# A change to a kernel

A Trainium2 kernel in raw Bass. Each change is traced through the code before it is run; then its result is given, and at the end why.

## The inputs

From the reference program:

~~~python
D_MODEL = 1024
BATCH = 1
SEQ = 256
DEPTH = 2
N_META = 16
D_MIX = D_MODEL
POOL_WIDTH = D_MIX // 4
POOL_WINDOWS = (2, 4, 8, 16)
POOL_GROUP = POOL_WIDTH // len(POOL_WINDOWS)
CONV_WIDTH = D_MIX // 4
CONV_K = 3
GLA_WIDTH = D_MIX // 2
GLA_HEADS = 4
GLA_DV = GLA_WIDTH // GLA_HEADS
GLA_DK = GLA_DV // 2
GLA_KW = GLA_HEADS * GLA_DK
GLA_GATE_RANK = 16
GLA_TAU = 16.0
GLA_CHUNK = 64
D_FF = 2816
FFN_RESID = 0.5
EPS = 1e-6
PROJ_SIZES = (POOL_WIDTH, CONV_WIDTH, CONV_WIDTH, CONV_WIDTH, GLA_KW, GLA_KW, GLA_WIDTH, GLA_GATE_RANK, GLA_WIDTH)
D_PROJ = sum(PROJ_SIZES)
kernel_name = 'hymba_pool_conv_gla_macaron_block'
_drawn_inputs = setup_inputs
def setup_inputs(seed: int = 0) -> dict:
    key = jax.random.key(seed)
    ks = jax.random.split(key, 22)
    f32 = jnp.float32
    nrm = lambda k, shape, s: jax.random.normal(k, shape, f32) * s
    gain = lambda k, shape: 1.0 + 0.02 * jax.random.normal(k, shape, f32)
    return {
        'x': nrm(ks[0], (BATCH, SEQ, D_MODEL), 1.0),
        'meta': nrm(ks[1], (N_META, D_MODEL), 1.0),
        'ffn1_pre': gain(ks[2], (DEPTH, D_MODEL)),
        'ffn1_post': gain(ks[3], (DEPTH, D_MODEL)),
        'ffn1_wg': nrm(ks[4], (DEPTH, D_MODEL, D_FF), D_MODEL ** -0.5),
        'ffn1_wu': nrm(ks[5], (DEPTH, D_MODEL, D_FF), D_MODEL ** -0.5),
        'ffn1_wd': nrm(ks[6], (DEPTH, D_FF, D_MODEL), D_FF ** -0.5),
        'mix_pre': gain(ks[7], (DEPTH, D_MODEL)),
        'mix_post': gain(ks[8], (DEPTH, D_MODEL)),
        'w_in': nrm(ks[9], (DEPTH, D_MODEL, D_PROJ), D_MODEL ** -0.5),
        'pool_w': nrm(ks[10], (DEPTH, len(POOL_WINDOWS), POOL_GROUP, POOL_GROUP), POOL_GROUP ** -0.5),
        'pool_scale': gain(ks[11], (DEPTH, POOL_WIDTH)),
        'conv_w': nrm(ks[12], (DEPTH, CONV_K, CONV_WIDTH), CONV_K ** -0.5),
        'gla_w2': nrm(ks[13], (DEPTH, GLA_GATE_RANK, GLA_KW), GLA_GATE_RANK ** -0.5),
        'gla_b2': nrm(ks[14], (DEPTH, GLA_KW), 0.01),
        'gla_norm': gain(ks[15], (DEPTH, GLA_WIDTH)),
        'w_out': nrm(ks[16], (DEPTH, D_MIX, D_MODEL), D_MIX ** -0.5),
        'ffn2_pre': gain(ks[17], (DEPTH, D_MODEL)),
        'ffn2_post': gain(ks[18], (DEPTH, D_MODEL)),
        'ffn2_wg': nrm(ks[19], (DEPTH, D_MODEL, D_FF), D_MODEL ** -0.5),
        'ffn2_wu': nrm(ks[20], (DEPTH, D_MODEL, D_FF), D_MODEL ** -0.5),
        'ffn2_wd': nrm(ks[21], (DEPTH, D_FF, D_MODEL), D_FF ** -0.5),
    }
def setup_inputs(seed=0):
    import zlib
    import numpy as np
    out = dict(_drawn_inputs(seed))
    spreads = {}
    factors = {'ffn1_post': 3.232,
     'mix_post': 2.691,
     'pool_scale': 12.181,
     'gla_b2': 8.0,
     'gla_norm': 13.593,
     'ffn2_pre': 4.072,
     'ffn2_post': 16.417}
    for name, (base, spread) in spreads.items():
        noise = np.random.default_rng([zlib.crc32(name.encode()), seed]).standard_normal(out[name].shape)
        drawn = base * np.exp(spread * noise) if base else spread * noise
        out[name] = __import__('jax').numpy.asarray(drawn.astype(out[name].dtype))
    for name, factor in factors.items():
        out[name] = (out[name] * factor).astype(out[name].dtype)
    return out
~~~

## The kernel

This version passes the check below. Parts that the changes do not touch are left out, as marked.

~~~python
from contextlib import ExitStack
import numpy as np
import concourse.bass as bass
from concourse import mybir
ALU = mybir.AluOpType
ACT = mybir.ActivationFunctionType
F32 = mybir.dt.float32
F32R = mybir.dt.float32r
I32 = mybir.dt.int32
U32 = mybir.dt.uint32
P = 128
NMETA = 16
D = 1024
KT = D // P
# ... lines 15 to 19 left out
RING = 4
UNIT = 2048
DOWN_K = (6, 6, 5, 5)
LAST_K = (4, 4, 4, 4, 4, 2)
# ... lines 24 to 27 left out
ORDER = (0, 1, 4, 5, 6, 7, 2, 3)
# ... lines 29 to 45 left out
        at = P + (g // 2) * T
        c[(g % 2) * 64:(g % 2) * 64 + 64, at:at + T] = 1.0 / np.minimum(t + 1, w)
    s, t = np.arange(P)[:, None] % 32, np.arange(32)[None, :]
    at = P + 2 * T
# ... lines 50 to 54 left out
def trunk(nc, x, meta, ffn1_pre, ffn1_post, ffn1_wg, ffn1_wu, ffn1_wd, mix_pre, mix_post, w_in,
# ... lines 56 to 58 left out
    T = SEQ + NMETA
    DEPTH = w_in.shape[0]
    TAIL = T - 2 * P
    FFN_UNITS = 2 * GROUPS + 4 * len(DOWN_K)
    phases = []
    u0 = 0
# ... lines 65 to 75 left out
    def weights(ph):
        wg, wu, wd = (ffn1_wg, ffn1_wu, ffn1_wd) if ph["kind"] == "ffn1" else (ffn2_wg, ffn2_wu, ffn2_wd)
        tiled = lambda w: w[ph["layer"]].rearrange("(k p) n -> p k n", p=P)
        return tiled(wg), tiled(wu), tiled(wd)
    ctx = ExitStack()
    with ctx:
        def sb(name, shape, dt=F32):
            return ctx.enter_context(nc.sbuf_tensor(name, shape, dt))
        def sem(name):
            return ctx.enter_context(nc.semaphore(name))
        h = sb("h", [P, KT, T])
        x_hi = sb("x_hi", [P, KT, T], F32R)
        x_lo = sb("x_lo", [P, KT, T], F32R)
# ... lines 89 to 92 left out
        raw = sb("raw", [P, RING, UNIT])
        w_hi = sb("w_hi", [P, RING, UNIT], F32R)
        w_lo = sb("w_lo", [P, RING, UNIT], F32R)
# ... lines 96 to 101 left out
        eps = sb("eps", [P, 1])
# ... lines 103 to 105 left out
        ident = cst[:, 0:P]
        inv_count = cst[:, P:P + 2 * T].rearrange("p (a t) -> p a t", a=2)
        r_mem = nc.dram_tensor("r_mem", [2 * DEPTH, 4, T // 4], F32, kind="Internal").ap()
# ... lines 109 to 111 left out
        mean4 = sb("mean4", [P, T // 4])
        root4 = sb("root4", [P, T // 4])
# ... lines 114 to 139 left out
        x_tok = place("x_tok", [P, 2, D])
        meta_tok = place("meta_tok", [NMETA, D])
# ... lines 142 to 175 left out
        ps = ctx.enter_context(nc.psum_tensor("ps", [P, 8, 512], F32))
        raw_in = [sem(f"raw_in{i}") for i in range(RING)]
        unit_hi = sem("unit_hi")
        unit_lo = sem("unit_lo")
        unit_used = sem("unit_used")
        ident_in = sem("ident_in")
        gain_in = sem("gain_in")
        par_in = sem("par_in")
# ... lines 184 to 196 stand in the diff
        staged = [sem(f"staged{i}") for i in range(4)]
        par_ready = sem("par_ready")
        h_ready = sem("h_ready")
        xh_ready = sem("xh_ready")
        xl_ready = sem("xl_ready")
        sq_ready = sem("sq_ready")
        ss_pre = sem("ss_pre")
        pre_root = sem("pre_root")
        pre_inv = sem("pre_inv")
        pre_bc = sem("pre_bc")
        r_stored = sem("r_stored")
# ... lines 208 to 214 left out
        r_post_out = sem("r_post_out")
# ... lines 216 to 287 left out
        for name, _, per in rows:
# ... lines 289 to 295 left out
        def load_rows(eng, name, src, per, landed):
            r0 = C[name][0]
            if name == "conv_w":
                by_tile = src.rearrange("l j (a p) -> (l j a) p", p=P)
            else:
                by_tile = src.rearrange("l (a p) -> (l a) p", p=P)
            eng.dma_start(par_rows[r0:r0 + DEPTH * per, :], by_tile).then_inc(landed, 16)
        def f32(ap):
            return ap.bitcast(F32)
        def quarters(x_, t0):
            return x_[:, t0:T].rearrange("p (j t) -> p j t", j=4)
        def squares(blk, pair):
            if phases[blk]["kind"] == "mix":
                return sq_odd if pair % 2 else dec[:, pair // 2]
            return sq_all[:, 2 * pair:2 * pair + 2]
        def spread(ph_t0, n):
# ... lines 312 to 317 stand in the diff
            return x_lo if ph["kind"] == "mix" else up_lo
        def spread_post(ph_t0):
            return ps[:, 2:6, 0:(T - ph_t0) // 4]
        POST = {"ffn1": "ffn1_post", "mix": "mix_post", "ffn2": "ffn2_post"}
        PRE = {"ffn1": "ffn1_pre", "mix": "mix_pre", "ffn2": "ffn2_pre"}
# ... lines 323 to 334 left out
        @block.sync
        def _(sp):
            def load(slot, value, *copies):
                sp.wait_ge(unit_lo, value)
# ... lines 339 to 354 stand in the diff
            def constant_loads():
                sp.dma_start(cst[:, P:], consts[:, P:]).then_inc(masks_in, 16)
                for j in range(4):
                    sp.dma_start(w2[32 * j:32 * j + NMETA, :, :], gla_w2.rearrange("l r n -> r l n")).then_inc(mix_in, 16)
                for l in range(DEPTH):
                    sp.dma_start(w_glow[:, l * KT:(l + 1) * KT, :],
                                 w_in[l].rearrange("(k p) n -> p k n", p=P)[:, :, C_GLOW:C_GLOW + NMETA])\
                      .then_inc(glow_in, 16)
                sp.wait_ge(zeroed, 1)
                for g in range(2):
                    sp.dma_start(wp[g * 64:g * 64 + 64, :, :, g * 64:g * 64 + 64].rearrange("c l a d -> c (l a) d"),
                                 pool_w.rearrange("l (a g) c d -> g c (l a) d", g=2)[g]).then_inc(mix_in, 16)
            for ph in phases:
                u0, layer = ph["u0"], ph["layer"]
                if ph["kind"] != "mix":
                    wg, wu, wd = weights(ph)
                    def up_unit(j, value, cols):
                        slot = (u0 + j) % RING
                        dst = raw[:, slot].rearrange("p (s k n) -> p s k n", s=2, k=4)
                        ks = slice(4 * (j % 2), 4 * (j % 2) + 4)
# ... lines 375 to 386 left out
                    if ph["b"] == NB - 1:
                        for half in range(2):
                            k0, cols = 0, slice(half * 512, half * 512 + 512)
                            for j, nk in enumerate(LAST_K):
                                u = u0 + UP_UNITS + len(LAST_K) * half + j
                                dst = raw[:, u % RING, 0:nk * 512].rearrange("p (k n) -> p k n", k=nk)
# ... lines 393 to 396 left out
                            if half == 0:
                                sp.wait_ge(unit_used, u0 + UP_UNITS + RING)
# ... lines 399 to 401 left out
                    with sp.Fori(0, KT // 2) as i:
                        k0 = 0
                        for j, nk in enumerate(DOWN_K):
                            slot = (u0 + UP_UNITS + j) % RING
                            dst = raw[:, slot, 0:nk * 256].rearrange("p (k n) -> p k n", k=nk)
                            cols = bass.ds(i * 256, 256)
# ... lines 408 to 410 left out
                else:
                    wi = w_in[layer].rearrange("(k p) n -> p k n", p=P)
                    wo = w_out[layer].rearrange("(k p) n -> p k n", p=P)
                    def block_unit(j, w, k0, nk, c0, n):
                        slot = (u0 + j) % RING
                        dst = raw[:, slot, 0:nk * n].rearrange("p (k n) -> p k n", k=nk)
                        half = nk // 2
# ... lines 418 to 421 left out
                    for j, (_, c0) in enumerate(PROJ):
# ... lines 423 to 425 left out
            for n, (tt, half) in enumerate(((0, 0), (0, 1), (1, 0), (1, 1))):
                cols = slice(half * 512, half * 512 + 512)
                sp.wait_ge(staged[n], 1)
                sp.dma_start(out[0, tt * P:(tt + 1) * P, cols], out_tok[:, tt, cols]).then_inc(done_out, 16)
            sp.wait_ge(done_out, 64)
        @block.scalar
        def _(act):
            dummies = iter(range(tables.shape[1]))
            def load_table(function):
                n = next(dummies)
# ... lines 436 to 443 stand in the diff
            def high(slot, n, arrived, free):
                act.wait_ge(raw_in[slot], arrived)
                act.wait_ge(unit_used, free)
                act.activation(w_hi[:, slot, 0:n], raw[:, slot, 0:n], ACT.Copy).then_inc(unit_hi, 1)
            def high_unit(u, n):
                high(u % RING, n, 32 * (u // RING + 1), u + 1)
            def split_h(bnd, gain, layer, t0):
# ... lines 451 to 457 stand in the diff
                        act.wait_ge(out_mm, bnd)
                    act.activation(x_hi[:, kk, t0:T], h[:, kk, t0:T], ACT.Copy,
                                   scale=col(gain, layer, kk)).then_inc(xh_ready, 1)
                    act.activation(f[:, kk, t0:T], h[:, kk, t0:T], ACT.Square).then_inc(sq_ready, 1)
                act.activation(r_post_sb[:, t0:T], r_post[:, t0:T], ACT.Copy).then_inc(r_post_in_sb, 1)
            def pair_evac(blk, pair, bank, t0, sem_, count):
                src = ps[:, bank:bank + 2, 0:T - t0]
                mix = phases[blk]["kind"] == "mix"
                if pair < 3:
                    act.wait_ge(sem_, count)
                    dst = squares(blk, pair)
                    act.activation(dst[:, :, t0:T], src, ACT.Square).then_inc(sq_pair, 1)
                    act.activation(f[:, 2 * pair:2 * pair + 2, t0:T], src, ACT.Copy).then_inc(pair_out, 1)
                else:
                    if mix:
                        act.wait_ge(sq_used, phases[blk]["m"] + 1)
                    dst = squares(blk, 3)
                    act.wait_ge(tile_done, blk + 1)
                    act.activation(dst[:, 0, t0:T], src[:, 0], ACT.Square).then_inc(sq_pair, 1)
                    act.wait_ge(sem_, count)
                    act.activation(dst[:, 1, t0:T], src[:, 1], ACT.Square).then_inc(sq_pair, 1)
            def high_ahead(ph, t0):
                nx = phases[ph["b"] + 1]
                act.wait_ge(gains_ready, 1)
                for n, kk in enumerate(AHEAD):
                    act.activation(x_hi[:, n, t0:T], h[:, kk, t0:T], ACT.Copy,
                                   scale=col(PRE[nx["kind"]], nx["layer"], kk)).then_inc(old_hi, 1)
                act.wait_ge(pair_out, 4 * ph["b"] + 2)
                for n, kk in enumerate(AHEAD):
                    act.activation(x_hi[:, 2 + n, t0:T], f[:, kk, t0:T], ACT.Copy,
                                   scale=both(ph["b"], n)).then_inc(old_hi, 1)
# ... lines 489 to 534 stand in the diff
                    fi = ph["f"]
                    def group(parity, ua, i4, i32, idx, dst, first=False):
                        high(ua % RING, UNIT, i32 + 32 * (ua // RING + 1), i4 + (ua + 1))
                        if first:
                            load_table(ACT.Silu)
# ... lines 540 to 542 left out
                        high((ua + 1) % RING, UNIT, i32 + 32 * ((ua + 1) // RING + 1), i4 + (ua + 2))
                        act.wait_ge(hid_mul, idx)
                        act.activation(dst, up[:, parity, :, t0:T], ACT.Copy).then_inc(hid_hi_ready, 1)
                    group(0, u0 + RING, 0, 0, GROUPS * fi + 1, hid_hi[:, 0:2, t0:T], first=True)
                    with act.Fori(0, GROUPS // 2) as i:
                        for g in (1, 2):
                            group(g % 2, u0 + 2 * g + RING, i * 4, i * 32, i * 2 + (GROUPS * fi + g + 1),
                                  hid_hi[:, bass.ds(i * 4 + 2 * g, 2), t0:T])
                    d0 = u0 + UP_UNITS
                    if bnd == NB - 1:
# ... lines 553 to 555 left out
                        for tt in range(2):
                            act.wait_ge(tok_ms, tt + 1)
# ... lines 558 to 573 left out
                else:
# ... lines 575 to 577 left out
                    def decays(j):
                        act.wait_ge(dec_arg, JOBS * m + j + 1)
                        n = T if j < TAILED or j == JOBS - 1 else 2 * P
                        if j == 0:
                            act.activation(inv_dec[:, :, :], dec[:, 0], ACT.Exp, scale=-1.0 / TAU).then_inc(inv_exp, 1)
# ... lines 583 to 585 left out
                    def scores_out(j):
                        act.wait_ge(job_mm, JOBS * m + j + 1)
                        bank = job_bank(j)
                        if j < JOBS - 2:
                            bs = 2 * BASE << (j - 1)
                            hf = bs // 2
                            for o in range(0, P, bs):
                                src = ps[o:o + hf, bank:bank + 2, 0:4 * hf].rearrange("p r (g t) -> p r g t", g=4)
                                dst = s_all[o:o + hf, :, :, o + hf:o + bs].rearrange("p c (a r) t -> p r (c a) t", r=2)
# ... lines 595 to 702 left out
        def _(v_):
# ... lines 704 to 712 left out
            def low_unit(u, n):
                low(u % RING, n, u + 1)
            def tok(r, a, t0):
                return r[:, t0:T].unsqueeze(1).to_broadcast([P, a, T - t0])
            def new_h(bnd, post, pre, layer, layer_pre, t0):
                def low_x(n):
                    kk = ORDER[n]
                    v_.wait_ge(xh_ready, 8 * bnd + n + 1)
                    v_.scalar_tensor_tensor(x_lo[:, kk, t0:T], h[:, kk, t0:T], col(pre, layer_pre, kk),
                                            f32(x_hi[:, kk, t0:T]), ALU.mult, ALU.subtract).then_inc(xl_ready, 1)
# ... lines 723 to 759 left out
                if phases[bnd]["kind"] == "mix":
                    v_.wait_ge(pre_inv, bnd + 1)
                    v_.wait_ge(glow_mm, phases[bnd]["m"] + 1)
                    w4 = T // 4
                    v_.tensor_tensor(glow, ps[:, 5, 0:w4], root4[:, 0:w4], ALU.mult).then_inc(glow_out, 1)
                for n in range(6, KT):
                    low_x(n)
            def low_ahead(ph, t0):
                nx, lo = phases[ph["b"] + 1], lows(ph)
                for n, kk in enumerate(AHEAD):
                    v_.wait_ge(old_hi, 4 * ph["b"] + n + 1)
                    v_.scalar_tensor_tensor(lo[:, n, t0:T], h[:, kk, t0:T], col(PRE[nx["kind"]], nx["layer"], kk),
                                            f32(x_hi[:, n, t0:T]), ALU.mult, ALU.subtract).then_inc(old_lo, 1)
                for n, kk in enumerate(AHEAD):
                    v_.wait_ge(old_hi, 4 * ph["b"] + n + 3)
                    v_.scalar_tensor_tensor(lo[:, 2 + n, t0:T], f[:, kk, t0:T], both(ph["b"], n),
                                            f32(x_hi[:, 2 + n, t0:T]), ALU.mult, ALU.subtract).then_inc(old_lo, 1)
            def invert(root, count, done, t0):
                w4 = (T - t0) // 4
                v_.wait_ge(root, count)
                v_.reciprocal(root4[:, 0:w4], mean4[:, 0:w4]).then_inc(done, 1)
            def last_rows(u0):
# ... lines 782 to 784 left out
                def gained(tt, half):
                    cols = slice(half * 512, half * 512 + 512)
# ... lines 787 to 791 left out
                v_.wait_ge(unit_used, d0 + len(LAST_K) + RING)
# ... lines 793 to 797 left out
                for tt in range(2):
                    v_.wait_ge(tok_mm, tt + 1)
# ... lines 800 to 803 left out
                    v_.scalar_tensor_tensor(last_ms[:, tt, 0:1], moments[:, tt, 0:1], moments[:, tt, 0:1],
                                            moments[:, tt, 1:2], ALU.mult, ALU.add).then_inc(tok_ms, 1)
                    gained(tt, 1)
                    v_.wait_ge(tok_rms, tt + 1)
                    c = mark(v_.reciprocal(last_inv[:, tt, 0:1], last_rms[:, tt, 0:1]))
                    v_.wait_ge(dve, c)
                    for half in range(2):
                        cols = slice(half * 512, half * 512 + 512)
                        v_.wait_ge(ends_tr, 2 + KT + 2 * tt + half + 1)
                        v_.scalar_tensor_tensor(out_tok[:, tt, cols], out_tok[:, tt, cols], last_inv[:, tt, 0:1],
                                                ps[:, 2 * tt + half, :], ALU.mult, ALU.add)\
                          .then_inc(staged[2 * tt + half], 1)
            def other_parameters():
                v_.wait_ge(ends_tr, 1 + KT + 1)
                c = mark(v_.tensor_copy(par[:, n_first:n_rows], ps[:, 2, n_first:n_rows]))
                v_.wait_ge(dve, c)
                for name in ("ffn1_post", "ffn2_post"):
                    cs = slice(C[name][0], C[name][0] + DEPTH * KT)
                    last = v_.tensor_scalar(par[:, cs], par[:, cs], 0.5, None, ALU.mult)
                c = mark(last)
# ... lines 824 to 873 stand in the diff
                if ph["kind"] != "mix":
                    fi = ph["f"]
                    def group(parity, ua, i4, idx, first=False):
                        low(ua % RING, UNIT, i4 + (ua + 1))
                        g_src = ps[:, 4 * parity:4 * parity + 2, 0:T - t0]
                        if first and bnd:
                            v_.wait_ge(unit_used, i4 + (ua + 2))
# ... lines 881 to 884 left out
                        if first:
                            v_.wait_ge(r_pre_in, 16 * (fi + 1))
                        v_.wait_ge(unit_used, i4 + (ua + 2))
# ... lines 888 to 925 left out
                else:
# ... lines 927 to 1075 left out
                    v_.reciprocal(la[:, 1, 0:wo], la[:, 0, 0:wo]).then_inc(o_inv, 1)
# ... lines 1077 to 1105 left out
        def _(pool):
# ... lines 1107 to 1111 left out
            pool.sem_inc(hid_lo_ready, 1)
            pool.sem_inc(hid_lo_ready, 1)
            def add_squares(blk, pairs, t0):
# ... lines 1115 to 1119 left out
                    step_[0] += 1
                    pool.wait_ge(sq_step, step_[0])
                if pairs == 2:
                    pool.sem_inc(sq_used, 1)
                pool.tensor_tensor(acc[:, 0, t0:T], acc[:, 0, t0:T], acc[:, 1, t0:T], ALU.add).then_inc(sq_acc, 1)
# ... lines 1125 to 1134 stand in the diff
                    add_h_squares(bnd, t0)
                if ph["kind"] != "mix":
                    fi = ph["f"]
                    def group(parity, idx, dst_hi, dst_lo):
                        pool.wait_ge(silu_done, idx)
# ... lines 1140 to 1143 left out
                        pool.tensor_tensor(dst_lo, up[:, parity, :, t0:T], f32(dst_hi), ALU.subtract)\
                            .then_inc(hid_lo_ready, 1)
                    group(0, GROUPS * fi + 1, hid_hi[:, 0:2, t0:T], hid_lo[:, 0:2, t0:T])
                    with pool.Fori(0, GROUPS // 2) as i:
                        for g in (1, 2):
                            tiles = bass.ds(i * 4 + 2 * g, 2)
                            group(g % 2, i * 2 + (GROUPS * fi + g + 1), hid_hi[:, tiles, t0:T], hid_lo[:, tiles, t0:T])
                    if bnd < NB - 1:
# ... lines 1152 to 1158 stand in the diff
                    pool.memset(z_pad[:, :, 0:2], 0.0)
                    if ph["t_out"]:
                        pool.memset(q[:, :, 0:ph["t_out"]], 0.0)
                    pool.memset(qd[:, 1], 0.0)
# ... lines 1163 to 1212 left out
        def _(pe):
# ... lines 1214 to 1217 left out
            def unit(slot, count, view, k_list, m_list, bank, xs, t0, k_first, k_last, high=None, low=None,
                     m_sets=None, after=None, before_last=None, at=-1, between=None):
                pe.wait_ge(unit_lo, count)
                xh, xl = xs
                m_sets = m_sets or [m_list]
                def low_part(kk, kg, ms_):
                    pe.wait_ge(*low(kg))
                    for mm in ms_:
                        last = pe.matmul(ps[:, bank + mm, 0:T - t0], view(w_hi, kk, mm), xl[:, kg, t0:T],
                                         start=False, stop=kg == k_last)
                    return last
                for n, ms_ in enumerate(m_sets):
                    for kk, kg in enumerate(k_list):
# ... lines 1231 to 1233 left out
                        if high:
                            pe.wait_ge(*high(kg))
# ... lines 1236 to 1250 left out
                last.then_inc(unit_used, 1)
            def up_view(slot):
                def view(w, kk, mm):
                    tiles = w[:, slot].rearrange("p (s k n) -> p s k n", s=2, k=4)
                    return tiles[:, mm // 2, kk, (mm % 2) * P:(mm % 2 + 1) * P]
                return view
            def k_view(slot, nk, n):
                def view(w, kk, mm):
                    return w[:, slot, 0:nk * n].rearrange("p (k n) -> p k n", k=nk)[:, kk, mm * P:(mm + 1) * P]
                return view
            def add_tile(bank, src, t0, first, last):
                w4 = (T - t0) // 4
                for j in range(4):
                    ins = pe.matmul(ps[32 * j:32 * j + 32, bank, 0:w4], ones[:, 0:32],
                                    src[:, t0 + j * w4:t0 + (j + 1) * w4], start=first, stop=last)
                return ins
            def spread_roots(t0, done, bank=4):
                w4 = (T - t0) // 4
# ... lines 1269 to 1271 left out
                ins.then_inc(done, 1)
# ... lines 1273 to 1286 left out
            def opening(ph, view_of, t0):
                u0, bnd = ph["u0"], ph["b"]
                def first_token(mm):
                    return ph["t_out"] if ph["kind"] == "mix" and mm < 2 else t0
# ... lines 1291 to 1293 left out
                def decay_gate():
                    pe.wait_ge(r_pre_out, ph["m"] + 1)
                    pe.wait_ge(mix_in, 96)
                    w4 = T // 4
                    for a in range(2):
                        for j in range(4):
                            rows_ = slice(32 * j, 32 * j + NMETA)
# ... lines 1301 to 1319 stand in the diff
                    if ph["kind"] == "mix":
                        pe.wait_ge(glow_ready, 1)
                        w4 = T // 4
                        for kk in range(KT):
                            for j in range(4):
                                last = pe.matmul(ps[32 * j:32 * j + NMETA, 5, 0:w4], w_glow[:, ph["layer"] * KT + kk, :],
                                                 h[:, kk, j * w4:(j + 1) * w4], start=kk == 0, stop=kk == KT - 1)
                        last.then_inc(glow_mm, 1)
                def low_products():
                    for n, kg in enumerate(ORDER):
                        if n == 0:
                            sums()
                        if ph["kind"] == "mix" and n == 2:
                            pe.wait_ge(out_scaled, bnd)
                            spread_pre()
                        if ph["kind"] == "mix" and n == 5:
                            decay_gate()
                        view = view_of((u0 + kg // 4) % RING)
                        pe.wait_ge(xl_ready, 8 * bnd + n + 1)
                        for mm in range(2 if kg in AHEAD else 0, 4):
                            ta = first_token(mm)
                            last = pe.matmul(ps[:, mm, ta - t0:T - t0], view(w_hi, kg % 4, mm), x_lo[:, kg, ta:T],
# ... lines 1342 to 1377 stand in the diff
                        ta = first_token(mm)
# ... lines 1379 to 1392 stand in the diff
                at = ta - nx["t_in"]
                n, kk, lo = 2 * src + tile, AHEAD[tile], lows(ph)
                for mm in m_list:
                    last = mm3(ps[:, bank + mm, at:at + T - ta], view(w_hi, kk, mm), view(w_lo, kk, mm), x_hi[:, n, ta:T],
                               lo[:, n, ta:T], tile == 0, src == 1 and tile == 1)
                return last
            def last_down(d0, hid_tile, ups):
                def products(half, j, tt):
                    u = d0 + len(LAST_K) * half + j
                    nk, k0 = LAST_K[j], sum(LAST_K[:j])
                    o = ps[:, 4 + 2 * half + tt, :]
                    rows_ = slice(NMETA + tt * P, NMETA + (tt + 1) * P)
                    w = lambda w_, kk: w_[:, u % RING, kk * 512:(kk + 1) * 512]
                    pe.wait_ge(unit_lo, u + 1 + RING)
                    for kk in range(nk):
                        kg = k0 + kk
                        if half == 0 and tt == 0:
                            pe.wait_ge(*hid_tile(kg))
                        pe.matmul(o, hid_hi[:, kg, rows_], w(w_hi, kk), start=kg == 0, stop=False)
                        pe.matmul(o, hid_lo[:, kg, rows_], w(w_hi, kk), start=False, stop=False)
                        last = pe.matmul(o, hid_hi[:, kg, rows_], w(w_lo, kk), start=False, stop=kg == FT - 1)
                    return last
                def residual(tt, half):
# ... lines 1416 to 1418 left out
                    last.then_inc(ends_tr, 1)
                n = len(LAST_K)
                for half in range(2):
                    for j in range(n if half == 0 else n - 2):
                        products(half, j, 0)
                        products(half, j, 1).then_inc(unit_used, 1)
# ... lines 1425 to 1433 left out
            def stay_warm(bank, products):
                for _ in range(products):
                    pe.matmul(ps[:, bank, 0:T], ones[:, 0:P], ones[:, :], start=True, stop=True)
            for _ in range(RING):
                pe.sem_inc(unit_used, 1)
            pe.wait_ge(ones_set, 1)
            stay_warm(0, WARM_START)
            pe.wait_ge(ident_in, 16)
            pe.wait_ge(gain_in, 16)
            pe.transpose(ps[:, 2, 0:n_first], par_rows[0:n_first, :], ident[0:n_first, 0:n_first]).then_inc(ends_tr, 1)
            pe.wait_ge(meta_in, 16)
            for kk in range(KT):
# ... lines 1446 to 1462 stand in the diff
                if ph["kind"] != "mix":
                    fi = ph["f"]
                    def group(parity, ja, i4, idx):
                        pe.wait_ge(up_evac, idx)
                        for j in range(2):
                            u = u0 + ja + j
                            unit(u % RING, i4 + (u + 1 + RING), up_view(u % RING), range(4 * j, 4 * j + 4), range(4),
                                 4 * parity, xs, t0, 0, KT - 1)
                    pe.wait_ge(up_evac, GROUPS * fi + 1)
# ... lines 1472 to 1478 stand in the diff
                    d0 = u0 + UP_UNITS
                    hid = (hid_hi, hid_lo)
                    pe.wait_ge(up_evac, GROUPS * fi + GROUPS + 1)
                    def hid_tile(kg):
                        return (hid_lo_ready, GROUPS * fi + kg // 2 + 1 + 2)
                    if bnd == NB - 1:
                        last_down(d0, hid_tile, GROUPS * fi + GROUPS + 2)
                        continue
                    for pair in range(KT // 2):
                        if pair == 2 and bnd == 0:
                            pe.wait_ge(par_in, 16 * (len(rows) - 1))
                            pe.transpose(ps[:, 2, 0:n_rows], par_rows[0:n_rows, :], ident[0:n_rows, 0:n_rows])\
                              .then_inc(ends_tr, 1)
                        if pair >= 2:
                            pe.wait_ge(pair_out, 4 * bnd + pair - 1)
                        k0 = 0
# ... lines 1495 to 1508 left out
                else:
# ... lines 1510 to 1512 left out
                    def part(name, bank, k0, k1):
                        u = u0 + 2 + names.index(name)
                        view = k_view(u % RING, 8, 256)
                        ta = proj_from(ph, name)
                        if k0 == 0:
                            pe.wait_ge(unit_lo, u + 1 + RING)
# ... lines 1519 to 1522 left out
                        if k1 == KT:
                            last.then_inc(unit_used, 1)
# ... lines 1525 to 1677 left out
~~~

## The check

Each version is built for the chip and then run in the instruction-level simulator with its race detector on. The run must end, and the outputs must be finite and agree with the reference within bounds. A version can fail by a data race, a semaphore race, a deadlock, NaN or inf, wrong values, a read of memory that it has not written, or a refusal by the build. The simulator fills memory that was never written with NaN and refuses most reads of bytes that still belong to an earlier tile. The race detector takes semaphore waits and drains, with what follows from them, as order. Queue order serves between TensorE's matmuls and transposes, except in the row-tile case below; on another engine it does not order a compute instruction's write after an earlier compute instruction's read, whatever the distance. It also counts as data races, when nothing orders them, two engines on one PSUM bank and 32-partition quadrant, reads included; two matmuls from different row tiles of one tiling mode into one bank and quadrant; and two Pool instructions in which different Q7 cores both read or both write the same 16 partitions, the cores being counted from each operand's start partition. A wait on an engine's compute instruction covers its earlier compute instructions. Most reads of SBUF or PSUM bytes last written under another tensor's name are refused, padding included.

## Change 1, to the kernel above

~~~diff
--- before.py
+++ after.py
@@ -184,13 +184,15 @@
         masks_in = sem("masks_in")
         mix_in = sem("mix_in")
         x_in = [sem(f"x_in{i}") for i in range(2)]
+        x_sq = sem("x_sq")
+        second_in = sem("second_in")
         meta_in = sem("meta_in")
         meta_tr = sem("meta_tr")
         meta_h = sem("meta_h")
-        first_up_in = sem("first_up_in")
         first_in = sem("first_in")
         first_hi = sem("first_hi")
         first_lo = sem("first_lo")
+        pool_lo = sem("pool_lo")
         zeroed = sem("zeroed")
         ones_set = sem("ones_set")
         ends_tr = sem("ends_tr")
@@ -312,6 +314,8 @@
             w = (T - ph_t0) // 4
             src = ps[:, 4:8, 0:w]
             return src if n == 1 else src.unsqueeze(1).to_broadcast([P, n, 4, w])
+        def k_part(w, u, k0, nk):
+            return w[:, u % RING].rearrange("p (s k n) -> p s k n", s=2, k=4)[:, :, k0:k0 + nk]
         r_post = ps[:, 4, P:P + T]
         r_post_sb = sq_odd[:, 0]
         def lows(ph):
@@ -339,16 +343,13 @@
                 for dst, src in copies:
                     sp.dma_start(dst, src).then_inc(raw_in[slot], 16)
             def first_unit():
-                wg, wu, _ = weights(phases[0])
                 dst = raw[:, 0].rearrange("p (s k n) -> p s k n", s=2, k=4)
                 sp.dma_start(meta_tok[:, :], meta).then_inc(meta_in, 16)
-                for half in range(2):
-                    cols, ks = slice(half * 512, half * 512 + 512), slice(2 * half, 2 * half + 2)
-                    for tt in range(2):
-                        sp.dma_start(x_tok[:, tt, cols], x[0, tt * P:(tt + 1) * P, cols]).then_inc(x_in[half], 16)
-                    if half:
-                        sp.dma_start(dst[:, 0, ks], wg[:, ks, 0:256]).then_inc(raw_in[0], 16)
-                    sp.dma_start(dst[:, 1, ks], wu[:, ks, 0:256]).then_inc(raw_in[0] if half else first_up_in, 16)
+                for tt in range(2):
+                    sp.dma_start(x_tok[:, tt, :], x[0, tt * P:(tt + 1) * P, :]).then_inc(x_in[tt], 16)
+                for ks, landed in ((slice(1, 2), second_in), (slice(2, 4), raw_in[0])):
+                    for s_, w in enumerate(weights(phases[0])[0:2]):
+                        sp.dma_start(dst[:, s_, ks], w[:, ks, 0:256]).then_inc(landed, 16)
             def other_rows():
                 for name, src, per in rows[1:]:
                     load_rows(sp, name, src, per, par_in)
@@ -436,8 +437,8 @@
                 act.activation(tables[:, n:n + 1], ones[:, 0:1], function)
             act.dma_start(cst[:, 0:P], consts[:, 0:P]).then_inc(ident_in, 16)
             load_rows(act, *rows[0], gain_in)
-            act.dma_start(raw[:, 0, 0:512].rearrange("p (k n) -> p k n", k=2), weights(phases[0])[0][:, 0:2, 0:256])\
-               .then_inc(first_in, 16)
+            for s_, w in enumerate(weights(phases[0])[0:2]):
+                act.dma_start(raw[:, 0, 1024 * s_:1024 * s_ + 256], w[:, 0, 0:256]).then_inc(first_in, 16)
             act.wait_ge(ones_set, 1)
             act.wait_ge(eps_set, 1)
             load_table(ACT.Sqrt)
@@ -451,7 +452,7 @@
                 act.wait_ge(post_scaled, bnd)
                 act.activation(quarters(r_post, t0), spread_post(t0), ACT.Copy).then_inc(r_post_out, 1)
                 for n, kk in enumerate(ORDER):
-                    act.wait_ge(h_ready, 8 * bnd + n + 1)
+                    act.wait_ge(h_ready, 8 * (bnd - 1) + n + 1)
                     if n == 0:
                         act.wait_ge(old_mm, bnd)
                     if kk == AHEAD[0]:
@@ -489,46 +490,57 @@
             def high_x(kk):
                 act.wait_ge(h_ready, kk + 1)
                 act.activation(x_hi[:, kk, :], h[:, kk, :], ACT.Copy, scale=col("ffn1_pre", 0, kk)).then_inc(xh_ready, 1)
-            def first_high():
-                tiles = lambda w: w[:, 0].rearrange("p (s n) -> p s n", s=2)[:, :, 512:1024]
-                act.wait_ge(raw_in[0], 32)
-                act.activation(tiles(w_hi), tiles(raw), ACT.Copy).then_inc(unit_hi, 1)
-            def first_part(s_, arrived):
-                act.wait_ge(arrived, 16)
-                act.activation(w_hi[:, 0, 1024 * s_:1024 * s_ + 512], raw[:, 0, 1024 * s_:1024 * s_ + 512], ACT.Copy)\
-                   .then_inc(first_hi, 1)
-            first_part(0, first_in)
-            first_part(1, first_up_in)
+            def high_part(u, k0, nk, arrived, count, done):
+                act.wait_ge(arrived, count)
+                act.activation(k_part(w_hi, u, k0, nk), k_part(raw, u, k0, nk), ACT.Copy).then_inc(done, 1)
+            def x_squares(n, rows_, src):
+                act.activation(src, src, ACT.Square, accum_out=mean4[0:rows_, n:n + 1]).then_inc(x_sq, 1)
+            high_part(0, 0, 1, first_in, 32, first_hi)
             act.wait_ge(par_ready, 1)
+            act.wait_ge(meta_h, 1)
             high_x(0)
+            high_part(0, 1, 1, second_in, 32, first_hi)
             high_x(1)
-            first_high()
+            high_part(0, 2, 2, raw_in[0], 32, unit_hi)
             high_x(2)
             high_x(3)
-            high_unit(1, UNIT)
-            for kk in range(4, KT):
-                high_x(kk)
-            for kk in range(KT):
-                act.activation(f[:, kk, :], h[:, kk, :], ACT.Square).then_inc(sq_ready, 1)
+            high_part(1, 0, 2, raw_in[1], 32, first_hi)
+            high_x(4)
+            high_x(5)
+            high_part(1, 2, 2, raw_in[1], 32, unit_hi)
+            high_x(6)
+            high_x(7)
             high_unit(2, UNIT)
+            for tt in range(2):
+                x_squares(tt, P, x_tok[:, tt, :])
+            x_squares(2, NMETA, meta_tok[:, :])
             for ph in phases:
                 u0, layer, bnd, t0 = ph["u0"], ph["layer"], ph["b"], ph["t_in"]
                 if bnd:
                     split_h(bnd, {"ffn1": "ffn1_pre", "mix": "mix_pre", "ffn2": "ffn2_pre"}[ph["kind"]], layer, t0)
                 w4 = (T - t0) // 4
-                act.wait_ge(ss_pre, bnd + 1)
-                act.activation(mean4[:, 0:w4], ps[:, 4, 0:w4], ACT.Sqrt, bias=eps[:, :],
-                               scale=1.0 / D).then_inc(pre_root, 1)
+                if bnd:
+                    act.wait_ge(ss_pre, bnd)
+                    act.activation(mean4[:, 0:w4], ps[:, 4, 0:w4], ACT.Sqrt, bias=eps[:, :],
+                                   scale=1.0 / D).then_inc(pre_root, 1)
+                else:
+                    act.wait_ge(x_sq, 3)
+                    act.activation(mean4[:, 0:3], mean4[:, 0:3], ACT.Sqrt, bias=eps[:, :], scale=1.0 / D).then_inc(pre_root, 1)
+                    act.wait_ge(pre_inv, 1)
+                    whole = r_mem[0].rearrange("j t -> (j t)")
+                    for n, (to, rows_) in enumerate(((NMETA, P), (NMETA + P, P), (0, NMETA))):
+                        act.dma_start(whole[to:to + rows_].rearrange("(p a) -> p a", a=1), root4[0:rows_, n:n + 1])                           .then_inc(r_stored, 16)
                 if ph["kind"] == "mix":
                     high_unit(u0 + 3, UNIT)
                     act.wait_ge(pre_bc, ph["m"] + 1)
                     act.activation(quarters(r_pre, t0), spread(t0, 1), ACT.Copy).then_inc(r_pre_out, 1)
                 else:
                     fi = ph["f"]
-                    act.wait_ge(pre_inv, bnd + 1)
-                    act.dma_start(r_mem[fi, :, 0:w4], root4[0:P:32, 0:w4]).then_inc(r_stored, 16)
+                    if bnd:
+                        act.wait_ge(pre_inv, bnd + 1)
+                        act.dma_start(r_mem[fi, :, 0:w4], root4[0:P:32, 0:w4]).then_inc(r_stored, 16)
                     high_unit(u0 + 3, UNIT)
-                    act.wait_ge(r_stored, 16 * (fi + 1))
+                    act.wait_ge(r_stored, 16 * (fi + 3))
                     act.dma_start(quarters(r_pre, t0), r_mem[fi:fi + 1, :, 0:w4].to_broadcast([P, 4, w4]))\
                        .then_inc(r_pre_in, 16)
                 if ph["kind"] != "mix":
@@ -824,50 +836,51 @@
                 v_.wait_ge(dve, c)
                 v_.sem_inc(par_ready, 1)
             v_.memset(ones[:, :], 1.0).then_inc(ones_set, 1)
+            v_.memset(mean4[:, 0:4], 1.0)
             v_.memset(eps[:, :], EPS).then_inc(eps_set, 1)
             for _ in range(RING):
                 v_.sem_inc(unit_lo, 1)
             v_.sem_inc(up_evac, 1)
             v_.sem_inc(up_evac, 1)
-            def first_low():
-                tiles = lambda w: w[:, 0].rearrange("p (s n) -> p s n", s=2)[:, :, 512:1024]
-                v_.wait_ge(unit_hi, 1)
-                v_.tensor_tensor(tiles(w_lo), tiles(raw), f32(tiles(w_hi)), ALU.subtract).then_inc(unit_lo, 1)
-            def first_part(s_):
-                part_ = slice(1024 * s_, 1024 * s_ + 512)
-                v_.wait_ge(first_hi, s_ + 1)
-                v_.tensor_tensor(w_lo[:, 0, part_], raw[:, 0, part_], f32(w_hi[:, 0, part_]), ALU.subtract)\
-                  .then_inc(first_lo, 1)
+            def low_part(u, k0, nk, highs, count, done):
+                v_.wait_ge(highs, count)
+                v_.tensor_tensor(k_part(w_lo, u, k0, nk), k_part(raw, u, k0, nk), f32(k_part(w_hi, u, k0, nk)),
+                                 ALU.subtract).then_inc(done, 1)
             v_.wait_ge(ends_tr, 1)
             v_.tensor_copy(par[:, 0:n_first], ps[:, 2, 0:n_first]).then_inc(par_ready, 1)
             v_.wait_ge(meta_tr, 1)
             v_.tensor_copy(h[:, :, 0:NMETA], ps[:, 3, 0:KT * NMETA].rearrange("p (k t) -> p k t", k=KT)).then_inc(meta_h, 1)
+            def first_h(kk, n):
+                v_.wait_ge(ends_tr, 2 + 2 * (kk // 2 + 1) - 1)
+                src = ps[:, 4 + kk // 2, 2 * P * (kk % 2):2 * P * (kk % 2 + n)].rearrange("p (k t) -> p k t", k=n)
+                v_.tensor_copy(h[:, kk:kk + n, NMETA:T], src).then_inc(h_ready, n)
             def low_x(kk):
+                v_.wait_ge(meta_h, 1)
                 v_.wait_ge(xh_ready, kk + 1)
                 v_.scalar_tensor_tensor(x_lo[:, kk, :], h[:, kk, :], col("ffn1_pre", 0, kk),
                                         f32(x_hi[:, kk, :]), ALU.mult, ALU.subtract).then_inc(xl_ready, 1)
-            def first_h(kk):
-                v_.wait_ge(ends_tr, kk + 2)
-                v_.tensor_copy(h[:, kk, NMETA:T], ps[:, 4 + kk % 4, 0:2 * P]).then_inc(h_ready, 1)
-            first_h(0)
-            first_h(1)
-            first_part(0)
-            first_part(1)
-            first_h(2)
-            first_h(3)
-            first_low()
-            for kk in range(4):
-                low_x(kk)
-            for kk in range(4, KT):
-                first_h(kk)
-            low_unit(1, UNIT)
+            low_part(0, 0, 1, first_hi, 1, first_lo)
+            first_h(0, 1)
+            first_h(1, 1)
+            first_h(2, 2)
+            low_x(0)
+            low_part(0, 1, 1, first_hi, 2, first_lo)
+            low_x(1)
+            first_h(4, 2)
+            low_part(0, 2, 2, unit_hi, 1, unit_lo)
+            low_x(2)
+            low_x(3)
+            first_h(6, 2)
+            low_part(1, 0, 2, first_hi, 3, first_lo)
             for kk in range(4, KT):
                 low_x(kk)
-            v_.wait_ge(unit_hi, 3)
-            v_.tensor_tensor(w_lo[:, 2, 0:UNIT // 2], raw[:, 2, 0:UNIT // 2], f32(w_hi[:, 2, 0:UNIT // 2]), ALU.subtract)
-            invert(pre_root, 1, pre_inv, 0)
-            v_.tensor_tensor(w_lo[:, 2, UNIT // 2:UNIT], raw[:, 2, UNIT // 2:UNIT], f32(w_hi[:, 2, UNIT // 2:UNIT]),
-                             ALU.subtract).then_inc(unit_lo, 1)
+            v_.wait_ge(pool_lo, 1)
+            v_.sem_inc(unit_lo, 1)
+            low_part(2, 0, 2, unit_hi, 3, first_lo)
+            v_.wait_ge(pool_lo, 2)
+            v_.sem_inc(unit_lo, 1)
+            v_.wait_ge(pre_root, 1)
+            v_.reciprocal(root4[:, 0:3], mean4[:, 0:3]).then_inc(pre_inv, 1)
             for ph in phases:
                 u0, layer, bnd, t0 = ph["u0"], ph["layer"], ph["b"], ph["t_in"]
                 low_unit(u0 + 3, UNIT)
@@ -1125,10 +1138,14 @@
             step_ = [0]
             def add_h_squares(bnd, t0):
                 for n in (0, 2, 4):
-                    pool.wait_ge(sq_ready, 8 * bnd + n + 2)
-                    pool.wait_ge(h_ready, 8 * bnd + n + 4)
+                    pool.wait_ge(sq_ready, 8 * (bnd - 1) + n + 2)
+                    pool.wait_ge(h_ready, 8 * (bnd - 1) + n + 4)
                     pool.tensor_tensor(f[:, ORDER[n], t0:T], f[:, ORDER[n], t0:T], f[:, ORDER[n + 1], t0:T], ALU.add)\
                         .then_inc(sq_sum, 1)
+            for u in (1, 2):
+                pool.wait_ge(unit_hi, u + 1)
+                pool.tensor_tensor(k_part(w_lo, u, 2, 2), k_part(raw, u, 2, 2), f32(k_part(w_hi, u, 2, 2)), ALU.subtract)\
+                    .then_inc(pool_lo, 1)
             for ph in phases:
                 bnd, t0 = ph["b"], ph["t_in"]
                 if bnd:
@@ -1152,7 +1169,7 @@
                         add_squares(bnd, 3, t0)
                 else:
                     m = ph["m"]
-                    pool.wait_ge(ss_pre, bnd + 1)
+                    pool.wait_ge(ss_pre, bnd)
                     pool.memset(s_c[:, :, :, :], 0.0)
                     pool.memset(s_last[:, :, :], 0.0)
                     pool.memset(s_all.rearrange("p c h t -> p (c h) t")[:, :, 0:P], 0.0)
@@ -1301,19 +1318,10 @@
                             last = pe.matmul(ps[:, 4 + j, a * w4:(a + 1) * w4], w2[rows_, ph["layer"], a * P:(a + 1) * P],
                                              glow[rows_, :], start=True, stop=True)
                     last.then_inc(z_mm, 1)
-                def with_low(j):
-                    view = view_of((u0 + j) % RING)
-                    for kk in range(4):
-                        kg = 4 * j + kk
-                        pe.wait_ge(xl_ready, kg + 1)
-                        for mm in range(4):
-                            last = pe.matmul(ps[:, mm, 0:T], view(w_hi, kk, mm), x_lo[:, kg, :],
-                                             start=False, stop=kg == KT - 1)
-                    last.then_inc(unit_used, 1)
                 def sums():
                     pe.wait_ge(r_post_in_sb, bnd)
                     pe.wait_ge(sq_sum, 3 * bnd)
-                    pe.wait_ge(sq_ready, 8 * bnd + KT)
+                    pe.wait_ge(sq_ready, 8 * bnd)
                     for n in (0, 2, 4, 6, 7):
                         last = add_tile(4, f[:, ORDER[n]], t0, n == 0, n == KT - 1)
                     last.then_inc(ss_pre, 1)
@@ -1342,36 +1350,34 @@
                                              start=False, stop=kg == (7 if mm < 2 else AHEAD[-1]))
                     last.then_inc(unit_used, 2)
                 def first_units():
-                    def products(w, j, k_list):
-                        view = view_of(j)
-                        for kk in k_list:
-                            kg = 4 * j + kk
-                            pe.wait_ge(xh_ready, kg + 1)
-                            for mm in range(4):
-                                pe.matmul(ps[:, mm, 0:T], view(w, kk, mm), x_hi[:, kg, :],
-                                          start=kg == 0 and w is w_hi, stop=False)
+                    def products(w, xs_, kg):
+                        view = view_of(kg // 4)
+                        for mm in range(4):
+                            last = pe.matmul(ps[:, mm, 0:T], view(w, kg % 4, mm), xs_[:, kg, :],
+                                             start=kg == 0 and w is w_hi and xs_ is x_hi, stop=kg == KT - 1 and xs_ is x_lo)
+                        return last
+                    highs = ((first_hi, 1), (first_hi, 2), (unit_hi, 1), None, (first_hi, 3), None, (unit_hi, 2), None)
+                    lows_ = ((first_lo, 1), (first_lo, 2), (unit_lo, 1 + RING), None, (first_lo, 3), None, (pool_lo, 1), None)
                     pe.wait_ge(par_ready, 1)
                     pe.wait_ge(meta_h, 1)
-                    pe.wait_ge(first_hi, 2)
-                    products(w_hi, 0, (0, 1))
-                    first_tiles(4)
-                    pe.wait_ge(first_lo, 2)
-                    products(w_lo, 0, (0, 1))
-                    pe.wait_ge(unit_hi, 1)
-                    products(w_hi, 0, (2, 3))
-                    pe.wait_ge(unit_lo, 1 + RING)
-                    products(w_lo, 0, (2, 3))
-                    with_low(0)
-                    pe.wait_ge(unit_hi, 2)
-                    products(w_hi, 1, range(4))
-                    pe.wait_ge(unit_lo, 2 + RING)
-                    products(w_lo, 1, range(4))
+                    for kg in range(KT):
+                        pe.wait_ge(xh_ready, kg + 1)
+                        if highs[kg]:
+                            pe.wait_ge(*highs[kg])
+                        products(w_hi, x_hi, kg)
+                        if lows_[kg]:
+                            pe.wait_ge(*lows_[kg])
+                        products(w_lo, x_hi, kg)
+                        pe.wait_ge(xl_ready, kg + 1)
+                        last = products(w_hi, x_lo, kg)
+                        if kg % 4 == 3:
+                            last.then_inc(unit_used, 1)
                 if bnd == 0:
                     first_units()
-                if bnd:
-                    pe.wait_ge(r_post_out, bnd)
-                    pe.wait_ge(unit_lo, u0 + 2 + RING)
-                for n, kg in enumerate(ORDER if bnd else ()):
+                    return
+                pe.wait_ge(r_post_out, bnd)
+                pe.wait_ge(unit_lo, u0 + 2 + RING)
+                for n, kg in enumerate(ORDER):
                     view = view_of((u0 + kg // 4) % RING)
                     pe.wait_ge(xh_ready, 8 * bnd + n + 1)
                     for mm in range(2 if kg in AHEAD else 0, 4):
@@ -1379,14 +1385,7 @@
                         o = ps[:, mm, ta - t0:T - t0]
                         pe.matmul(o, view(w_hi, kg % 4, mm), x_hi[:, kg, ta:T], start=n == 0 and mm >= 2, stop=False)
                         pe.matmul(o, view(w_lo, kg % 4, mm), x_hi[:, kg, ta:T], start=False, stop=False)
-                if bnd:
-                    low_products()
-                    return
-                pe.wait_ge(sq_ready, KT)
-                for kk in range(KT):
-                    last = add_tile(4, f[:, kk], t0, kk == 0, kk == KT - 1)
-                last.then_inc(ss_pre, 1)
-                with_low(1)
+                low_products()
             def ahead_of(ph, nx, m_list, src, tile, bank):
                 view = up_view(nx["u0"] % RING) if nx["kind"] != "mix" else k_view(nx["u0"] % RING, 4, 512)
                 ta = nx["t_out"] if nx["kind"] == "mix" else nx["t_in"]
@@ -1446,17 +1445,13 @@
                 last = pe.transpose(ps[:, 3, kk * NMETA:(kk + 1) * NMETA], meta_tok[:, kk * P:(kk + 1) * P],
                                     ident[0:NMETA, 0:NMETA])
             last.then_inc(meta_tr, 1)
-            def first_tiles(k0):
-                pe.wait_ge(x_in[k0 // 4], 32)
-                for kk in range(k0, k0 + 4):
-                    if kk >= 4:
-                        pe.wait_ge(h_ready, kk - 3)
-                    for tt in range(2):
-                        last = pe.transpose(ps[:, 4 + kk % 4, tt * P:(tt + 1) * P],
-                                            x_tok[:, tt, kk * P:(kk + 1) * P], ident)
-                    last.then_inc(ends_tr, 1)
-            first_tiles(0)
-            stay_warm(0, 1)
+            for tt in range(2):
+                pe.wait_ge(x_in[tt], 16)
+                for kk in range(KT):
+                    at = 2 * P * (kk % 2) + tt * P
+                    last = pe.transpose(ps[:, 4 + kk // 2, at:at + P], x_tok[:, tt, kk * P:(kk + 1) * P], ident)
+                    if tt:
+                        last.then_inc(ends_tr, 1)
             for ph in phases:
                 u0, layer, bnd, t0 = ph["u0"], ph["layer"], ph["b"], ph["t_in"]
                 xs = (x_hi, x_lo)
@@ -1472,7 +1467,7 @@
                     opening(ph, up_view, t0)
                     if bnd:
                         pe.wait_ge(out_scaled, bnd)
-                    pe.wait_ge(pre_root, bnd + 1)
+                        pe.wait_ge(pre_root, bnd + 1)
                     with pe.Fori(0, GROUPS // 2) as i:
                         for g in (1, 2):
                             group(g % 2, 2 * g, i * 4, i * 2 + (GROUPS * fi + g + 1))
~~~

### Trace

1. The diff in order.
- Semaphores: `first_up_in` goes; `x_sq`, `second_in`, `pool_lo` come. `k_part` gives `[P,2,nk,256]` of a ring slot.
- Sync and Scalar queues: x arrives in two whole-token DMAs; unit 0 arrives as k 0 (`first_in`), k 1 (`second_in`), k 2-3 (`raw_in[0]`).
- `split_h`: the wait on `h_ready` becomes `8 * (bnd - 1) + n + 1`.
- Scalar prologue: high parts and `high_x` are interleaved; the squares of h into `f` are replaced by `x_squares` into `mean4`. The root for `bnd` 0 works on `mean4[:, 0:3]`, with three stores to `r_mem[0]` and `r_stored` waits at `16 * (fi + 3)`.
- Vector prologue: memset of `mean4`, `low_part`, `first_h(kk, n)`, bare `sem_inc(unit_lo)`.
- Pool: waits on `sq_ready` and `h_ready` drop by 8; Pool makes low halves of units 1 and 2; `ss_pre` waits drop by one.
- TensorE: `first_units` is rewritten, the sums for `bnd` 0 go, transposes fill banks 4-7 two tiles each, and the `pre_root` wait stands only for `bnd` > 0.

2. DMA counts. `first_in` gets 2×16 = 32, `second_in` 32, `raw_in[0]` 32, and each `x_in[tt]` 16. The waits are 32, 32, 32 and 16. Slot 0 offsets: the gate half at 0:256 and the up half at 1024:1280 match `k_part(…, 0, 0, 1)`. These close.

3. Transposes and `first_h`. Parameters give `ends_tr` 1, and each tt = 1 tile adds one, so 9 at the end. `first_h(0,1)` and `first_h(1,1)` wait for 2+2-1 = 3, so both tiles of bank 4 are in. `first_h(2,2)` waits 5, `(4,2)` waits 7, `(6,2)` waits 9. No bank is read while TensorE still writes it. Increments to `h_ready` are 1+1+2+2+2 = 8. `other_parameters` still waits 10 = 1+8+1.

4. Are the in-place squares of `x_tok` ordered behind the transposes' reads? Scalar passed `h_ready` 8 in `high_x(7)`, which Vector gave after `ends_tr` 9, and it also waited `meta_h` 1 for `meta_tok`. The reads are finished.

5. Is `mean4` written before it is read? Vector's memset of 1.0 on columns 0:4 precedes the eps memset with `eps_set`, which Scalar waits for. A wait on a compute instruction covers its engine's earlier compute instructions. The accumulator columns then land, and `x_sq` 3 stands before the Sqrt. Rows 16-127 of column 2 hold 1.0. Vector's reciprocal waits `pre_root` 1.

6. `r_mem[0]`: rows 16:144, 144:272 and 0:16 cover T = 272. `r_stored` reaches 48 = 16*(0+3) at `fi` 0; one more store makes 64 = 16*(1+3). Only the full total is awaited.

7. Unit products. `first_hi` 1, 2, 3 come from (0,k0), (0,k1), (1,k0-1); `unit_hi` 1, 2, 3 from the rest. TensorE's `highs` and `lows_` tuples match these, and kg 6 uses `pool_lo` 1. Two `unit_used` increments come at kg 3 and 7, as the old code gave.

8. `unit_lo` for unit 2: `low_part(2, 0, 2, unit_hi, 3, first_lo)`, then `wait_ge(pool_lo, 2)`, then `sem_inc(unit_lo, 1)`. Does anything show Vector's half finished? Pool depends only on `unit_hi` 3. No printed wait names `first_lo` 4. TensorE's first group waits `unit_lo` 7 and reads `w_lo[:, 2]`. The Trainium skill's PSUM page says that a semaphore update on a sequencer-only instruction is not a completion signal. `par_ready` elsewhere has a `dve` wait before its bare increment; here there is none. This is a suspicion of a race, depending on how the bare increment is ordered. Unit 1 has the same form for the refill of raw slot 1.

9. Counts on `sq_ready`. The eight `f` squares of `bnd` 0 are gone, so `bnd` 1 starts at 0. Pool waits 8*(bnd-1)+n+2, and TensorE's `sums` waits 8*bnd: both fit eight per boundary. `ss_pre` likewise begins at `bnd` 1; Scalar waits `bnd` and Pool waits `bnd`, consistent.

10. Counts on `h_ready`. Did its prologue increments vanish as well? No: `.then_inc(h_ready, n)` in `first_h` still gives 8 (step 3), and `high_x(kk)` consumes `kk + 1` of them. The old wait was `8 * bnd + n + 1`, meaning 8 from the prologue plus 8 per boundary, and `new_h`'s increments are unchanged.

11. Run `split_h` at `bnd` = 1. n = 0 waits `h_ready` 1, n = 7 waits 8; all were met in the prologue. Scalar then runs `activation(x_hi[:, kk, t0:T], h[:, kk, t0:T], …)` and the Square of h into `f`. The h update of this boundary lies in the left-out part of `new_h`. At `bnd` 2 the wait n = 0 is 9, met by boundary 1's first update. The guard lags one boundary each time.

12. Could another wait order the new h before Scalar's read? `post_scaled` precedes the copy of `r_post`; `old_mm` and `out_mm` concern TensorE products. Neither follows the h update of kk. Scalar's read of `h[:, kk]` and write of `f[:, kk]` therefore stand unordered against Vector's write of h and its read of `f`. Pool's `h_ready` waits 4, 6 and 8 at `bnd` 1 are stale too, so they no longer guard `f` either.

13. Weighing: the stale `h_ready` count is met at the first boundary on every schedule and leaves h and `f` unordered between Scalar and Vector. Wrong values would follow from the stale h, but the detector should report the access pair first. The bare `sem_inc` of step 8 would be an earlier fault of the same class if it counts. No wait was found that cannot be met. The forecast is a data race.

Verdict before the run: it fails with a data race (chance of passing: 3 in 100).

### Result

The version failed with a data race.

~~~text
RaceCondition: Single-core race (core 0)
WRITE(raw) without proper synchronization with prior op READ(raw) which is DVE instruction #18, but this WRITE is only synchronized with DVE instructions through #17. The current op is SDMA packets on HWDGE queue of SP (qSPDynamicHW) engines 0,1,2,3,4,5,6,7,8,9,10,11,12,13,14,15 (#15 on engine 0).
Prior Instruction I-1742 : DVE TensorTensor wait:S[first_hi]>=3 out=[dt.float32r@w_lo_set+2048:[[8192, 128], [1024, 2], [1, 512]]] in=[dt.float32@raw_set+2048:[[8192, 128], [1024, 2], [1, 512]], dt.float32@w_hi_set+2048:[[8192, 128], [1024, 2], [1, 512]]] op=AluOpType.subtract  update:S[first_lo]++1
Current Instruction I-134 :  SP DMACopy out=[dt.float32@raw_set+2048:[[8192, 128], [256, 4], [1, 256]], R64[SP_bcreg0_lo:SP_bcreg0_hi]] in=[dt.float32@in_ffn1_wg_set:R[SP_tmp_132][[2816, 128], [360448, 4], [1, 256]], R64[SP_bcreg0_lo:SP_bcreg0_hi]] queue=qSPDynamicHW mode=Copy oob_is_err=True cce_op=AluOpType.bypass single_packet=False ant_dge_precooked=True  update:S[raw_in1]+=16
~~~

## Trying a fix

Step 8 found it: I-1742, `low_part(1, 0, 2, …)`, reads `raw` slot 1 and raises only `first_lo` to 3, which Vector's bare `unit_lo` increment skips. Both handovers need their `first_lo` counts, 3 and 4. Step 12's stale `h_ready` waits also need `8 * bnd` back.

~~~diff
--- before.py
+++ after.py
@@ -453,5 +453,5 @@
                 act.activation(quarters(r_post, t0), spread_post(t0), ACT.Copy).then_inc(r_post_out, 1)
                 for n, kk in enumerate(ORDER):
-                    act.wait_ge(h_ready, 8 * (bnd - 1) + n + 1)
+                    act.wait_ge(h_ready, 8 * bnd + n + 1)
                     if n == 0:
                         act.wait_ge(old_mm, bnd)
@@ -875,7 +875,9 @@
             for kk in range(4, KT):
                 low_x(kk)
+            v_.wait_ge(first_lo, 3)
             v_.wait_ge(pool_lo, 1)
             v_.sem_inc(unit_lo, 1)
             low_part(2, 0, 2, unit_hi, 3, first_lo)
+            v_.wait_ge(first_lo, 4)
             v_.wait_ge(pool_lo, 2)
             v_.sem_inc(unit_lo, 1)
@@ -1140,5 +1142,5 @@
                 for n in (0, 2, 4):
                     pool.wait_ge(sq_ready, 8 * (bnd - 1) + n + 2)
-                    pool.wait_ge(h_ready, 8 * (bnd - 1) + n + 4)
+                    pool.wait_ge(h_ready, 8 * bnd + n + 4)
                     pool.tensor_tensor(f[:, ORDER[n], t0:T], f[:, ORDER[n], t0:T], f[:, ORDER[n + 1], t0:T], ALU.add)\
                         .then_inc(sq_sum, 1)
~~~

`first_lo` rises once in each of four `low_part` calls, so 3 and 4 are reached before their waits can block for good, and each `unit_lo` increment then follows both halves. `h_ready` starts boundary 1 at 8, so the restored counts match. The remaining risk is a hidden fault: the squares now write `x_tok` and `meta_tok` in place, and the placement of those tensors is left out. A pass is likelier than not. Chance of passing: 77 in 100.

The patched version passed the check.

The run confirms that the patched version passes the check; it was not run on a chip. The wait for `first_lo` 3 cures the reported fault, the wait for 4 closes the same gap for unit 2, and Vector gives up only running on past its own half before each bare increment. Scalar and Pool again wait for each `h` tile of the current boundary. The unit 2 wait and the two `h_ready` hunks were not tested alone, so none of them is proven by itself. The feared `x_tok` and `meta_tok` fault did not show.

## Why change 1 failed

The Trainium skill's PSUM page gives the rule: a semaphore update on a sequencer instruction waits only for dispatch of the earlier ones, not for their completion. Before the change, `low_unit(1, UNIT)` and the last `tensor_tensor` of unit 2 carried the `unit_lo` increment themselves, so it came with completion.

A second fault was mended with it. `first_h` still gives eight `h_ready` increments before boundary 1, so a wait there has to count from 8; `sq_ready` lost its eight and counts from 0.

On a chip the order of the bare increment is equally unguaranteed, so the refill could overwrite bytes still being read; actual corruption is not run, and the four `low_x` between make it a matter of timing.

The trace in hindsight. The trace put a different cause first: step 13 ranked the `h_ready` count above the bare increment. Step 8 held the real cause, with "Unit 1 has the same form for the refill of raw slot 1", but left it open as "a suspicion of a race, depending on how the bare increment is ordered".

Step 13 is false in "the detector should report the access pair first": the message names a read of `raw` against the slot 1 refill.

The result settles step 8's doubt for unit 1; unit 2's pair is not run alone. The `h_ready` fault of steps 11 and 12 is mended in the patched version, which waits `8 * bnd + n + 1` and `8 * bnd + n + 4`. Its own failure is not run, and those steps rested on the left-out part of `new_h`.

To carry over. When a bare `sem_inc` announces finished work, check that a wait or a drain covers the completion of every instruction it announces, the issuing engine's own included, before that increment; or put the increment on the producing instruction itself. A unit split between two engines is one such case.
